# A change to a kernel

A Trainium2 kernel in raw Bass. Each change is traced through the code before it is run; then its result is given, and at the end why.

## The inputs

From the reference program:

~~~python
D_MODEL = 1024
BATCH = 1
SEQ = 256
DEPTH = 2
DEC_BATCH = 1
DEC_SEQ = 64
PAST_LEN = 512
CHUNK = 64
EPS = 1e-6
NEG_INF = -1e30
POOL_WINDOWS = (2, 4, 8, 16)
POOL_GROUPS = 4
POOL_GROUP_DIM = D_MODEL // 8
POOL_WIDTH = POOL_GROUPS * POOL_GROUP_DIM
POOL_HIST = 16 - 1
SWA_HEADS = 8
SWA_KV_HEADS = 2
SWA_HEAD_DIM = 64
SWA_GROUP = SWA_HEADS // SWA_KV_HEADS
SWA_WIDTH = SWA_HEADS * SWA_HEAD_DIM
SWA_KV_WIDTH = SWA_KV_HEADS * SWA_HEAD_DIM
WINDOW = 128
WINDOW_CHUNKS = WINDOW // CHUNK
BAND = WINDOW + CHUNK
NUM_BUCKETS = 32
MAX_DISTANCE = 128
MLA_HEADS = 8
MLA_NOPE_DIM = 64
MLA_ROPE_DIM = 32
MLA_QK_DIM = MLA_NOPE_DIM + MLA_ROPE_DIM
MLA_V_DIM = 64
MLA_Q_LORA = 384
MLA_KV_LORA = 256
MLA_WIDTH = MLA_HEADS * MLA_V_DIM
ROPE_THETA = 10000.0
Q_BLOCK = 128
N_BRANCH = 3
D_FF = -(-8 * D_MODEL // (3 * 256)) * 256
OFF_SWA_Q = POOL_WIDTH
OFF_SWA_K = OFF_SWA_Q + SWA_WIDTH
OFF_SWA_V = OFF_SWA_K + SWA_KV_WIDTH
OFF_MLA_Q = OFF_SWA_V + SWA_KV_WIDTH
~~~

The reference program's inputs, by name, type and shape:

~~~text
x_prompt: float32 [1, 256, 1024]
x_sample: float32 [1, 64, 1024]
cache_mla_latent: float32 [2, 1, 512, 256]
cache_mla_krope: float32 [2, 1, 512, 32]
cache_swa_k: float32 [2, 1, 128, 2, 64]
cache_swa_v: float32 [2, 1, 128, 2, 64]
state_pool: float32 [2, 1, 15, 512]
rel_bias: float32 [32, 8]
norm_mix: float32 [2, 1024]
w_in: float32 [2, 1024, 5024]
pool_w: float32 [2, 4, 128, 128]
pool_scale: float32 [2, 512]
swa_q_norm: float32 [2, 64]
swa_k_norm: float32 [2, 64]
swa_sink: float32 [2, 8]
mla_q_norm: float32 [2, 384]
mla_w_qup: float32 [2, 384, 768]
mla_kv_norm: float32 [2, 256]
mla_w_kvup: float32 [2, 256, 1024]
mla_qk_q_norm: float32 [2, 96]
mla_qk_k_norm: float32 [2, 96]
w_branch_pool: float32 [2, 512, 1024]
w_branch_swa: float32 [2, 512, 1024]
w_branch_mla: float32 [2, 512, 1024]
w_out: float32 [2, 1024, 1024]
norm_ffn: float32 [2, 1024]
w_gate_up: float32 [2, 1024, 5632]
w_down: float32 [2, 2816, 1024]
~~~

## The kernel

This version passes the check below. Parts that the changes do not touch are left out, as marked.

~~~python
import math
from contextlib import ExitStack
import concourse.bass as bass
import numpy as np
from concourse import mybir
F32 = mybir.dt.float32
F32R = mybir.dt.float32r
ALU = mybir.AluOpType
ACT = mybir.ActivationFunctionType
AX = mybir.AxisListType
ds = bass.ds
DEPTH, D, SEQ, DEC, PAST = 2, 1024, 256, 64, 512
T = SEQ + DEC
KC = D // 128
# ... lines 15 to 26 left out
FULLW = HIST + SEQ + HIST + DEC
# ... lines 28 to 53 left out
N_KV, N_Q, N_SWK, NNORM = 0, 1, 2, 3
NSTAT = NNORM + 2
C_MIX, C_FFN, C_PS, C_SWQ, C_SWK, C_MQ, C_MKV, C_GQ, C_GK, C_SINK, NPAR = 0, 8, 16, 20, 21, 22, 25, 27, 28, 29, 33
S_COR, S_EPS, S_OWN, NCS = 384, 448, 450, 452
K_ONES, K_BLK, K_ID, K_TAB, K_COR, K_EPS, K_ROW, K_NEG, NCST = 0, 128, 256, 384, 704, 768, 770, 898, 962
TABLE = ((0, 0, 64, 32), (0, 32, 64, 32), (0, 96, 64, 32), (1, 32, 96, 32),
# ... lines 60 to 64 left out
def fresh(kb):
    return slice(0 if kb < KB - 1 else HALF, 128)
# ... lines 67 to 73 left out
class Signals:
    def __init__(self, sem):
# ... lines 76 to 79 left out
        self.cst_in = sem("cst_in")
        self.rb_in = sem("rb_in")
        self.x_ready = sem("x_ready")
        self.h_high = sem("h_high")
# ... lines 84 to 89 stand in the diff
        self.cache_k = sem("cache_k")
        self.cache_v = sem("cache_v")
        self.cache_hist = sem("cache_hist")
# ... lines 93 to 100 left out
        self.stat_full = sem("stat_full")
# ... lines 102 to 124 left out
        self.q_sum = sem("q_sum")
        self.sq_swk = sem("sq_swk")
# ... lines 127 to 184 left out
def trunk(nc, w_all, x_in, par_in, cst_in, rb_in, oh_in, lat_in, kr_in, swk_in, swv_in, hist_in,
          y_out, lat_out, kr_out, k_out, v_out, pool_out, scratch):
    base = [(nc.sbuf_base + 63) // 64 * 64]
    def at(name, shape, dt, offset):
        return nc.alloc_sbuf_tensor_at(name, shape, dt, offset=offset)
    def size(shape):
        return int(np.prod(shape[1:])) * 4
    def sb(name, shape, dt=F32):
        t = at(name, shape, dt, base[0])
        base[0] += (size(shape) + 31) // 32 * 32
# ... lines 195 to 199 left out
    rW = base[0]
    WH = sb("WH", [128, RING, 1024], F32R)
    WF = at("WF", [128, KC, 64], F32, rW + U_KR % RING * 4096)
    WL = sb("WL", [128, RING, 1024], F32R)
# ... lines 204 to 210 stand in the diff
    par = sb("par", [128, (DEPTH + 1) * NPAR])
    small = sb("small", [128, 32])
    rq = sb("rq", [128, 20])
# ... lines 214 to 216 left out
    r0 = base[0]
    yPH = sb("yPH", [128, 4, T], F32R)
    yPL = sb("yPL", [128, 4, T], F32R)
# ... lines 220 to 225 stand in the diff
    rQ = base[0]
    Q = sb("Q", [ROWS, MH, T])
    rz = base[0]
# ... lines 229 to 231 left out
    base[0] = rz + 10240
# ... lines 233 to 235 left out
    kT = sb("kT", [128, 448])
# ... lines 237 to 248 left out
    r2 = base[0]
# ... lines 250 to 285 left out
    assert o <= nc.sbuf_usable_end and base[0] <= nc.sbuf_usable_end, (o, base[0], nc.sbuf_usable_end)
# ... lines 287 to 290 left out
    fp = at("fp", [128, 2, T], F32, r2 + 8 * T * 4)
    rb = at("rb", [32, 8], F32, rQ + 7 * T * 4)
    onehot = at("onehot", [32, 256], F32, rQ + 7 * T * 4 + 64)
# ... lines 294 to 300 stand in the diff
        return 4 + 2 * (kb % 2)
    def sbank(idx):
        return (2, 2, 2, 3, 0)[idx]
    def home(u):
        r = u % NU
# ... lines 306 to 313 stand in the diff
    eps = cst[:, S_EPS:S_EPS + 1]
    eps64 = cst[:, S_EPS + 1:S_EPS + 2]
    def used(l, u):
# ... lines 317 to 378 left out
    def _(sp):
        lat = lat_in[0:1].rearrange("a p c n -> (a p) c n")
        sp.dma_start(ckv[:, :, T:T + 128], lat[:, :, 0:128]).then_inc(s.cache_lat[0], 16)
        sp.dma_start(raw[:, 0, :], w_all[stored(0)]).then_inc(raw_ready[0], 16)
        sp.dma_start(raw[:, 1, :], w_all[stored(1)]).then_inc(raw_ready[1], 16)
        sp.dma_start(cst[:, K_ID:K_ID + 128], cst_in[:, K_ID:K_ID + 128]).then_inc(s.id_in, 16)
        sp.dma_start(krT[64:96, T:NKEY], kr_in[0:1].rearrange("a p n -> (a p) n")).then_inc(s.cache_kr, 16)
        sp.dma_start(ckv[:, :, T + 128:NKEY], lat[:, :, 128:PAST]).then_inc(s.cache_lat[1], 16)
        sp.dma_start(par[:, 0:DEPTH * NPAR], par_in).then_inc(s.par_in, 16)
        sp.dma_start(X[:, 0:2, :], x_in[:, 0:2, :]).then_inc(s.x_in[0], 16)
        sp.dma_start(raw[:, 2, :], w_all[stored(2)]).then_inc(raw_ready[2], 16)
        sp.dma_start(X[:, 2:4, :], x_in[:, 2:4, :]).then_inc(s.x_in[1], 16)
        sp.dma_start(X[:, 4:8, :], x_in[:, 4:8, :]).then_inc(s.x_in[2], 16)
# ... lines 392 to 398 stand in the diff
        for i in range(1, EARLY):
            for q in range(RING):
                sp.wait_ge(s.split_ready, i * RING + (q - RING + 1) + (i * RING + q in (U_QUP + 4, U_QUP + 5)))
                sp.dma_start(raw[:, q, :], w_all[stored(i * RING + q)]).then_inc(raw_ready[q], 16)
# ... lines 403 to 405 left out
                if 4 <= n < 12:
                    table, row, at_row, rows = TABLE[n - 4]
                    sp.dma_start((cos, sin)[table][row:row + rows, :],
                                 cst_in[at_row:at_row + rows, K_TAB:K_TAB + T]).then_inc(s.tab_in, 16)
                if n < 8:
                    if n == 0:
                        sp.wait_ge(s.brel_copied, 1)
                    sp.dma_start(scratch.rearrange("h (q r) -> h q r", r=257)[n:n + 1, :, 0:255],
# ... lines 414 to 416 left out
                if n == 0:
                    sp.wait_ge(s.brel_out, 128)
                kv, t = divmod(n, 4)
                src = scratch[n, 63:63 + 64 * 256].rearrange("(q r) -> q r", q=64)[:, 0:BAND]
                sp.dma_start(bias[t % 2 * 64:t % 2 * 64 + 64, 2 * kv + t // 2, :], src).then_inc(s.bias_in, 16)
        for l in range(DEPTH):
            if l > 0:
                for u in range(l * NU, l * NU + EARLY * RING):
                    sp.wait_ge(s.split_ready, u - RING + 1 + (u % NU in (U_QUP + 4, U_QUP + 5)))
                    sp.dma_start(raw[:, u % RING, :], w_all[stored(u)]).then_inc(raw_ready[u % RING], 16)
            with sp.Fori(l * NU // RING + EARLY, (l + 1) * NU // RING) as i:
                for q in range(RING):
                    sp.wait_ge(s.split_ready, i * RING + (q - RING + 1))
                    sp.dma_start(raw[:, q, :], w_all[ds(i * RING + q, 1)].rearrange("a p n -> (a p) n")) \
                        .then_inc(raw_ready[q], 16)
        for q in range(LEAD):
            sp.wait_ge(s.split_ready, DEPTH * NU - RING + q + 1)
            sp.dma_start(raw[:, q, :], w_all[DEPTH * NU + q]).then_inc(raw_ready[q], 16)
        for k in range(KC):
            sp.wait_ge(s.x_ready, 16 * DEPTH + k + 1)
            sp.dma_start(y_out[:, k:k + 1, :], X[:, k:k + 1, :]).then_inc(s.y_done, 16)
        sp.wait_ge(s.y_done, 16 * KC)
        sp.wait_ge(s.out_lat, 16 * DEPTH)
        sp.wait_ge(s.out_rest, 5 * 16 * DEPTH)
        sp.wait_ge(s.out_k, 2 * 16 * DEPTH)
    @block.tensor
    def _(pe):
        mm = nc.tensor.matmul
        def products(out, slot, c0, cols, high, low, first, last):
            mm(out, WH[:, slot, c0:c0 + cols], high, start=first, stop=False)
            mm(out, WH[:, slot, c0:c0 + cols], low, start=False, stop=False)
            return mm(out, WL[:, slot, c0:c0 + cols], high, start=False, stop=last)
# ... lines 449 to 466 left out
        def latent_sum(l):
            b = stat_bank(l, N_KV + 1)
            pe.wait_ge(s.kv_sum, l + 1)
            mm(psum[:, b, 0:T], ones, SQ[:, 0, :], start=True, stop=True).then_inc(s.stat_full, 1)
        def two_dense(l, u, banks, ah, al, ready, value, done, between=None, cuts=(0, KC - 1, KC),
                      behind_keys=False):
            for k0, k1 in zip(cuts, cuts[1:]):
                if k1 == KC and between is not None:
                    between()
                for q in range(2):
# ... lines 477 to 480 left out
                    for k in range(k0, k1):
                        if q == 0:
                            pe.wait_ge(ready, value + k + 1)
                        last = products(psum[:, banks[q], 0:T], (u + q) % RING, k * 128, 128, ah[:, k, :], al[:, k, :],
                                        k == 0, k == KC - 1)
                    if k1 == KC:
                        last.then_inc(done, 1)
        def stat_bank(l, idx):
# ... lines 489 to 507 stand in the diff
                pe.wait_ge(s.cache_kr, 16 * l + 16)
            else:
                pe.wait_ge(s.kr_ready, l + 1)
# ... lines 511 to 514 left out
        def rope_columns(l):
            open_tile(l, T_KR)
            pe.wait_ge(s.split_ready, l * NU + U_KR + 1)
            for k in range(KC):
                half = slice(k % 2 * 64, k % 2 * 64 + 64)
                last = mm(psum[half, tbank(T_KR), 0:T], WF[:, k, :], X[:, k, :], start=k < 2, stop=k >= KC - 2)
            last.then_inc(s.tile_full, 1)
        def key_rows(l, kb):
# ... lines 523 to 535 left out
            keys = slice(KEY0[kb], KEY0[kb] + 128)
            wh, wl = (w[:, U_KVK, :].rearrange("k (p c n) -> k c p n", p=4, c=2) for w in (WKH, WKL))
            for c in range(2):
                mm(out, ckvH[:, c, keys], wh[:, c], start=c == 0, stop=False)
                mm(out, ckvL[:, c, keys], wh[:, c], start=False, stop=False)
            if kb == 0:
                pe.wait_ge(s.split_ready, l * NU + U_KVK + 1)
            for c in range(2):
                last = mm(out, ckvH[:, c, keys], wl[:, c], start=False, stop=c == 1)
            last.then_inc(s.kn_full, 1)
        def value_rows(l, kb):
# ... lines 547 to 556 left out
            keys = slice(KEY0[kb], KEY0[kb] + 128)
            for c in range(2):
                mm(out, ckvH[:, c, keys], WKH[:, U_KVV, c * 512:c * 512 + 512], start=c == 0, stop=False)
                mm(out, ckvL[:, c, keys], WKH[:, U_KVV, c * 512:c * 512 + 512], start=False, stop=False)
            if kb == 0:
                pe.wait_ge(s.split_ready, l * NU + U_KVV + 1)
            for c in range(2):
                last = mm(out, ckvH[:, c, keys], WKL[:, U_KVV, c * 512:c * 512 + 512], start=False, stop=c == 1)
            last.then_inc(s.v_full, 1)
        def turn_keys(l, kb):
            pe.wait_ge(s.kn_rope, l * KB + kb + 1)
            pe.wait_ge(s.kn_ready, l * KB + kb + 1)
            for h in range(MH):
# ... lines 570 to 574 left out
                rows = fresh(kb)
# ... lines 576 to 579 left out
        def scores(l, i, part=0):
            if i == 0:
# ... lines 582 to 584 left out
                pe.wait_ge(s.stat_applied, l * NNORM + N_SWK + 1)
# ... lines 586 to 589 left out
            if i < 5:
                k0, nk, _, _, _ = SWA[i]
                for tp in range(2):
                    for h in range(2):
                        for kv in range(2):
                            rows, half = slice(kv * 64, kv * 64 + 64), slice(h * 64, h * 64 + 64)
# ... lines 596 to 623 left out
        def turn(l, i):
# ... lines 625 to 628 left out
            if i < 5:
# ... lines 630 to 633 left out
                if second is not None:
                    flat = Ps[:].rearrange("p t k -> p (t k)")
# ... lines 636 to 644 left out
        def values(l, i):
# ... lines 646 to 653 left out
            if i < 5:
# ... lines 655 to 660 left out
                else:
                    pe.wait_ge(s.pt_copied_act, 7 * l + i - 1)
                    for tp in range(2):
                        rows = slice(tp * 64, tp * 64 + 64)
# ... lines 665 to 672 left out
            else:
# ... lines 674 to 676 left out
                rows = [slice(0, 64), slice(64, 128)]
# ... lines 678 to 685 left out
                for kk in range(5):
                    for hq in range(2):
                        c = 768 + kk * 128 + hq * 64
                        p = PTm[:, c:c + 64] if kk < 4 else pt[:, 0, rows[hq]]
                        last = mm(psum[rows[hq], b, SEQ:T], V[:, (3, 4, 5, 6, 2)[kk], cols[hq]], p,
# ... lines 691 to 715 left out
        for _ in range(WARM):
            mm(psum[:, tbank(3), 0:T], ssum[:, 0:128], ssum[:], start=True, stop=True)
        for l in range(DEPTH):
# ... lines 719 to 725 left out
            if l == 0:
                pe.wait_ge(s.rb_in, 32)
                mm(psum[0:8, 3, 256:512], rb[:], onehot[:], start=True, stop=True).then_inc(s.brel_mm, 1)
# ... lines 729 to 745 left out
                    turn_keys(l, kb - 1)
            for q in range(10):
                dense(l, U_POOL + q, T_POOL + q)
# ... lines 749 to 758 stand in the diff
                t = T_TV + half
                open_tile(l, t)
                for e, c0 in enumerate((VBLK[0:3], VBLK[3:5])[half]):
                    last = nc.tensor.transpose(psum[:, tbank(t), e * 128:e * 128 + 128], vT[:, c0:c0 + 128], ident)
                last.then_inc(s.tile_full, 1)
            pe.wait_ge(s.std_ready, l * NSTAT + NSTAT - 1)
            for tp in range(2):
                pe.wait_ge(s.sq_swq, 4 * l + 2 * tp + 2)
                for i in range(SW_ITEMS):
                    c = 32 + 4 * i + tp
                    for h in range(2):
                        half = slice(h * 64, h * 64 + 64)
                        last = mm(psum[half, 3, c:c + 3:2], sqw[:, tp, i, half], blk[:, 0:65:64], start=True, stop=True)
# ... lines 772 to 791 left out
            for g in range(2):
                gate(l, g)
                for h in range(4 * g, 4 * g + 4, 2):
                    pe.wait_ge(s.sq_mq, 8 * l + h + 2)
                    for b in range(5):
                        c = 5 * (h // 2) + b
                        for hq in range(2):
                            last = mm(psum[hq * 64:hq * 64 + 64, 3, c:c + 1], sqm[:, (h + hq) % 4, b * 64:b * 64 + 64],
# ... lines 800 to 857 left out
    def _(act):
        A = nc.scalar.activation
# ... lines 860 to 885 left out
        def norm_chunk(l, which, k, high=True, square=True):
            if high:
                act.wait_ge(s.x_ready, 16 * l + 8 * which + k + 1)
                A(AH[:, k, :], X[:, k, :], ACT.Copy, scale=col((C_MIX, C_FFN)[which] + k, l)).then_inc(s.h_high, 1)
            if square:
                if k >= 4:
                    act.wait_ge(s.sq_used, 16 * l + 8 * which + k - 3)
                A(SQ[:, k % 4, :], X[:, k, :], ACT.Square).then_inc(s.sq_ready, 1)
# ... lines 894 to 899 left out
        def root(l, n, rows, width, count, e=eps):
            idx = n + 1
            act.wait_ge(s.stat_full, l * NSTAT + idx + 1)
# ... lines 903 to 906 left out
            A(stdk[0:rows, n % 2, 0:width], psum[0:rows, sbank(idx), 0:width], ACT.Sqrt, scale=1.0 / count,
              bias=e[0:rows]).then_inc(s.std_ready, 1)
        def rope_rows(l, part):
# ... lines 910 to 913 left out
            A(krs[:, b0:b1, :], src, ACT.Square).then_inc(s.kr_square, 1)
        def key_square(l, kb):
# ... lines 916 to 918 left out
            A(sqn[:, kb % 2, :], psum[:, kbank(kb), :], ACT.Square).then_inc(s.k_square, 1)
        def value_copy(l, kb):
            rows = fresh(kb)
            act.wait_ge(s.v_full, l * KB + kb + 1)
            nc.scalar.copy(V[rows, VSLOT[kb], :], psum[rows, kbank(kb) + 1, :]).then_inc(s.v_ready, 1)
        def key_root(l, kb):
# ... lines 925 to 927 left out
            A(rk[:, kb, :], ssq[:, kb, :], ACT.Sqrt, scale=1.0 / QK, bias=krm[:, 1, kb:kb + 1]).then_inc(s.k_std, 1)
        def key_columns(l, kb):
            r0 = fresh(kb).start
# ... lines 931 to 942 left out
        def root_stream(l, which):
            idx = 0 if which == 0 else NSTAT - 1
            act.wait_ge(s.stat_full, l * NSTAT + idx + 1)
            A(stdk[:, 0, 0:T], psum[:, sbank(idx), 0:T], ACT.Sqrt, scale=1.0 / D, bias=eps).then_inc(s.std_ready, 1)
        def gate_tanh(l, g):
            act.wait_ge(s.tile_free, l * NT + gate_tile(g) + 1)
            A(G[:, g, :], G[:, g, :], ACT.Tanh, scale=0.5).then_inc(s.gate_ready, 1)
# ... lines 950 to 986 left out
        def ffn_pair(l, j, p, first=False):
            for q in (2 * p, 2 * p + 1):
# ... lines 989 to 996 left out
                if q == 2 * p:
# ... lines 998 to 1000 left out
                    A(fth[:, p, :], fa[:, p, :], ACT.Tanh, scale=0.5).then_inc(s.th_ready, 1)
        act.wait_ge(s.warm_zero, 1)
        A(small[:, 31:32], ssum[:, 0:1], ACT.Sqrt)
# ... lines 1004 to 1009 left out
        for l in range(DEPTH):
# ... lines 1011 to 1046 left out
                    norm_chunk(l, 0, k, high=False)
                    if k == 3:
                        key_columns(l, CACHED - 1)
            else:
# ... lines 1051 to 1057 stand in the diff
            lay = lambda a: a[ds(l, 1)]
            if l > 0:
                act.wait_ge(s.out_k, 2 * 16 * l)
            act.dma_start(kT[:, 256:384], lay(swk_in).rearrange("a p n -> (a p) n")).then_inc(s.cache_k, 16)
            act.wait_ge(s.tile_free, l * NT + T_KV + 2)
            A(SQ[:, 0:2, :], kvr[:], ACT.Square).then_inc(s.sq_kv, 1)
            root(l, N_KV, 128, T, 256)
            high(l, U_POOL)
            act.wait_ge(s.stat_applied, l * NNORM + N_KV + 1)
# ... lines 1067 to 1074 left out
            for kb in range(CACHED, KB):
# ... lines 1076 to 1080 left out
                else:
                    act.wait_ge(s.tile_free, l * NT + T_QL + 3)
                    A(SQ[:, 0:3, :], qlr[:], ACT.Square).then_inc(s.sq_q, 1)
            act.dma_start(full[:, :, HIST + SEQ:2 * HIST + SEQ],
# ... lines 1085 to 1089 left out
            for q in range(10):
# ... lines 1091 to 1093 left out
                if q == 5:
                    act.wait_ge(s.tile_free, l * NT + T_POOL + 4)
                    for e, c0 in ((0, SEQ), (1, HIST + SEQ + DEC)):
                        act.dma_start(pool_out[ds(l * 2 + e, 1)].rearrange("a p g n -> (a p) g n"),
# ... lines 1098 to 1104 stand in the diff
                    act.wait_ge(s.cache_v, 16 * l + 16)
                    for e, c0 in ((0, 128), (1, 320)):
                        act.dma_start(v_out[ds(l * 2 + e, 1)].rearrange("a p n -> (a p) n"),
                                      vT[:, c0:c0 + WINDOW]).then_inc(s.out_rest, 16)
                if q == 0:
                    root(l, N_Q, 128, T, 384)
                if q == 1:
                    act.wait_ge(s.stat_applied, l * NNORM + N_Q + 1)
# ... lines 1113 to 1119 left out
            A(rw[:], psum[:, 3, 32:52], ACT.Sqrt, scale=1.0, bias=eps64).then_inc(s.swq_root, 1)
            for g in range(4):
                act.wait_ge(s.tile_full, l * NT + T_PY + g + 1)
                A(yPH[:, g, :], psum[:, tbank(T_PY + g), 0:T], ACT.Copy, scale=col(C_PS + g, l)).then_inc(s.yp_high, 1)
# ... lines 1124 to 1137 left out
            for g in range(2):
# ... lines 1139 to 1141 left out
                if g == 0:
                    act.wait_ge(s.stat_applied, l * NNORM + N_SWK + 1)
# ... lines 1144 to 1146 left out
                for h in range(4 * g, 4 * g + 4):
# ... lines 1148 to 1150 left out
                    A(sqm[:, h % 4, :], Q[:, h, :], ACT.Square).then_inc(s.sq_mq, 1)
                if g == 0:
                    high(l, U_GATE + g + LEAD)
            act.wait_ge(s.stat_applied, l * NNORM + N_SWK + 1)
            act.wait_ge(s.cache_k, 16 * l + 16)
            for e, c0 in ((0, 128), (1, 320)):
                act.dma_start(k_out[ds(l * 2 + e, 1)].rearrange("a p n -> (a p) n"),
                              kT[:, c0:c0 + WINDOW]).then_inc(s.out_k, 16)
            act.wait_ge(s.mq_stat, 8 * l + 8)
            A(rq[:], psum[:, 3, 0:20], ACT.Sqrt, scale=1.0 / QK, bias=eps).then_inc(s.mq_root, 1)
# ... lines 1161 to 1185 left out
            for r in range(4):
# ... lines 1187 to 1189 left out
                for q in range(2):
                    act.wait_ge(s.tile_free, l * NT + t0 + q + 1)
                    A(gm[:, q, :], gm[:, q, :], ACT.Tanh, scale=0.5).then_inc(s.gate_ready, 1)
                high(l, u0 + 2 + LEAD)
                for q in range(2):
                    m = 2 * r + q
                    act.wait_ge(s.msum_ready, 8 * l + m + 1)
                    A(BH[:, m, :], msum[:, q, :], ACT.Copy, scale=0.5).then_inc(s.m_high, 1)
# ... lines 1198 to 1222 left out
    def _(dve):
        v = nc.vector
        TT, STT = v.tensor_tensor, v.scalar_tensor_tensor
        step = [0]
        def link(l, ins):
            ins.then_inc(s.dve_step, 1)
            step[0] += 1
            dve.wait_ge(s.dve_step, l * DVE_STEPS + step[0])
        def low(l, u):
# ... lines 1232 to 1238 left out
            TT(wl, raw[:, u % RING, :], wh.bitcast(F32), ALU.subtract).then_inc(s.split_ready, 1)
        def cached_low(l, part):
            keys = (slice(T, T + 128), slice(T + 128, NKEY))[part]
            dve.wait_ge(s.ckv_cache_high, 2 * l + part + 1)
            TT(ckvL[:, :, keys], ckv[:, :, keys], ckvH[:, :, keys].bitcast(F32), ALU.subtract).then_inc(s.ckv_ready, 1)
# ... lines 1244 to 1246 left out
        def scaled(l, t, out):
            p = full_tile(l, t)
            TT(out, p[:, 0:T], rstd[:], ALU.mult).then_inc(s.tile_free, 1)
        def norm_low(l, which, k):
            dve.wait_ge(s.h_high, 16 * l + 8 * which + k + 1)
            STT(AL[:, k, :], X[:, k, :], col((C_MIX, C_FFN)[which] + k, l), AH[:, k, :].bitcast(F32),
                ALU.mult, ALU.subtract).then_inc(s.h_ready, 1)
        def stream_rstd(l, which):
            dve.wait_ge(s.std_ready, l * NSTAT + (1 if which == 0 else NSTAT))
            v.reciprocal(rstd[:], stdk[:, 0, 0:T]).then_inc(s.rstd_ready, 1)
            dve.wait_ge(s.rstd_ready, 2 * l + which + 1)
        def recip(l, n, rows, width):
            dve.wait_ge(s.std_ready, l * NSTAT + n + 2)
# ... lines 1260 to 1262 left out
        def rope_mean(l, part):
            b = (slice(0, CACHED), slice(CACHED, KB))[part]
            dve.wait_ge(s.kr_square, 2 * l + part + 1)
            v.tensor_reduce(krm[:, 0, b], krs[:, b, :], AX.X, ALU.add).then_inc(s.kr_sum, 1)
            dve.wait_ge(s.kr_sum, 2 * l + part + 1)
            v.tensor_scalar(krm[:, 1, b], krm[:, 0, b], 1.0 / QK, EPS, ALU.mult, ALU.add).then_inc(s.kr_mean, 1)
# ... lines 1269 to 1282 left out
        def key_columns(l, kb):
            r0 = fresh(kb).start
# ... lines 1285 to 1304 left out
        def gate_out(l, g):
            p = full_tile(l, gate_tile(g))
            TT(G[:, g, :], p[:, 0:T], rstd[:], ALU.mult).then_inc(s.tile_free, 1)
        def softmax_start(l, i):
            dve.wait_ge(s.s_full, l * ITEMS + i + 1)
            if i < 5:
# ... lines 1311 to 1320 left out
                TT(small[:, 8:12], sink, small[:, 24:28], ALU.subtract).then_inc(s.s_sub, 1)
# ... lines 1322 to 1329 left out
        def softmax_end(l, i):
            dve.wait_ge(s.p_ready, l * ITEMS + i + 1)
            if i < 5:
# ... lines 1333 to 1336 left out
                link(l, TT(small[:, 20:24], small[:, 16:20], small[:, 12:16], ALU.add))
                link(l, v.reciprocal(small[:, 20:24], small[:, 20:24]))
                TT(P, P, small[:, 20:24, None].to_broadcast([128, 4, nk]), ALU.mult).then_inc(s.p_norm, 1)
                return
            link(l, v.reciprocal(small[:, 16:21], small[:, 8:13]))
# ... lines 1342 to 1351 left out
        def branch_out(l, b, m):
# ... lines 1353 to 1355 left out
            STT(G_, G_, 1.0, p[:, 0:T], ALU.add, ALU.mult).then_inc(s.tile_free, 1)
        def query_rope(l, r):
# ... lines 1358 to 1360 left out
            for c in range(4):
                src, dst = (slice(32 * b, 32 * b + 32) for b in (c, c ^ 1))
                ins = TT(ssum[dst], p[src, 0:T], sin[src], ALU.mult)
            ins.then_inc(s.q_sine, 1)
            dve.wait_ge(s.q_sine, 2 * l + r + 1)
            link(l, TT(p[:, 0:T], p[:, 0:T], cos, ALU.mult))
            for c in range(2):
                half = slice(64 * c, 64 * c + 64)
                ins = TT(Q[NOPE:ROWS, 4 * r + 2 * c, :], p[half, 0:T], ssum[half], ALU.add)
                ins.then_inc(s.tile_free if c else s.q_turned, 1)
        def ffn_product(l, j, f_off):
# ... lines 1372 to 1374 left out
            STT(fp[:, p, :], fth[:, p, :], 1.0, fab[:, p, :], ALU.add, ALU.mult).then_inc(s.fp_ready, 1)
        def ffn_low(l, j, f_off):
            dve.wait_ge(s.fp_ready, l * FC + j * 2 + (f_off + 1))
            dve.wait_ge(s.act_high, l * FC + j * 2 + (f_off + 1))
            STT(actL[:, ds(j * 2 + f_off, 1), :].rearrange("p a n -> p (a n)"), fp[:, f_off % 2, :], 0.5,
                actH[:, ds(j * 2 + f_off, 1), :].rearrange("p a n -> p (a n)").bitcast(F32),
                ALU.mult, ALU.subtract).then_inc(s.act_ready, 1)
        def ffn_pair(l, j, p, first=False):
# ... lines 1383 to 1385 left out
            for q, out in ((2 * p, fa), (2 * p + 1, fb)):
                u = U_FFN + q + LEAD
                dve.wait_ge(s.high_ready, l * NU + j * 4 + (u + 1))
                TT(WL[:, u % RING, :], raw[:, u % RING, :], WH[:, u % RING, :].bitcast(F32), ALU.subtract) \
                    .then_inc(s.split_ready, 1)
                if first and q == 0:
                    stream_rstd(l, 1)
                dve.wait_ge(s.tile_full, l * NT + j * 4 + (T_FFN + q + 1))
                TT(out[:, p, :], psum[:, tbank(T_FFN + q), 0:T], rstd[:], ALU.mult).then_inc(s.tile_free, 1)
# ... lines 1395 to 1400 stand in the diff
        low(0, U_KVV)
        cached_low(0, 1)
        for l in range(DEPTH):
            step[0] = 0
            dve.wait_ge(s.par_in, 16)
            TT(kgain[0:QK], col(C_GK, l, slice(0, QK)), col(C_GQ, l, slice(0, QK)), ALU.mult)
            for kb in range(CACHED):
                key_scale(l, kb)
                if kb == 0:
                    dve.wait_ge(s.gains_in, 32)
                    TT(kgain[QK:ROWS], gains[QK:ROWS, l, 1:2], gains[QK:ROWS, l, 0:1], ALU.mult).then_inc(s.gains, 1)
# ... lines 1412 to 1430 left out
            TT(WF[:], raw[:, U_KR % RING, :].rearrange("p (k c) -> p k c", k=KC)[:, :, 0:64],
               col(C_MIX, l, n=KC)[:, :, None].to_broadcast([128, KC, 64]), ALU.mult).then_inc(s.split_ready, 1)
            low(l, U_QL)
            low(l, U_QL + 1)
            stream_rstd(l, 0)
# ... lines 1436 to 1442 stand in the diff
            dve.wait_ge(s.tile_free, l * NT + T_KR + 1)
            link(l, TT(krt[64:128, 0, :], krt[64:128, 0, :], rstd[64:128], ALU.mult))
            TT(krt[64:96, 1, :], krt[64:96, 0, :], cos[64:96], ALU.mult)
            link(l, TT(krt[64:96, 2, :], krt[96:128, 0, :], sin[96:128], ALU.mult))
            TT(krT[64:96, 0:T], krt[64:96, 1, :], krt[64:96, 2, :], ALU.add).then_inc(s.kr_ready, 1)
            r = recip(l, N_KV, 128, T)
# ... lines 1449 to 1451 left out
            for c in range(2):
                dve.wait_ge(s.ckv_high, 2 * l + c + 1)
                ins = TT(ckvL[:, c, 0:T], ckv[:, c, 0:T], ckvH[:, c, 0:T].bitcast(F32), ALU.subtract)
# ... lines 1455 to 1462 left out
            for q in range(10):
                if q < 4:
# ... lines 1465 to 1467 left out
                    TT(full[:, q, HIST:HIST + SEQ], p[:, 0:SEQ], rstd[:, 0:SEQ], ALU.mult)
                    TT(full[:, q, 2 * HIST + SEQ:FULLW], p[:, SEQ:T], rstd[:, SEQ:T], ALU.mult) \
                        .then_inc(s.tile_free, 1)
                elif q < 6:
                    out = kT if q == 4 else vT
                    p = full_tile(l, T_POOL + q)
                    TT(out[:, 0:SEQ], p[:, 0:SEQ], rstd[:, 0:SEQ], ALU.mult)
                    TT(out[:, 384:448], p[:, SEQ:T], rstd[:, SEQ:T], ALU.mult).then_inc(s.tile_free, 1)
                else:
                    scaled(l, T_POOL + q, qsr[:, q - 6, :])
                if q == 0:
                    key_columns(l, KB - 1)
                    r = recip(l, N_Q, 128, T)
# ... lines 1481 to 1486 left out
                if 3 <= q < 7:
# ... lines 1488 to 1491 left out
                    ws = (wsum, wsum2)[g % 2][:, g % 2, :]
                    for a, b, n in ((HIST, 0, SEQ), (2 * HIST + SEQ, SEQ, DEC)):
                        ins = STT(tR[:, g % 3, b:b + n], ws[:, a:a + n], 1.0 / POOLS[g], full[:, g, a:a + n],
# ... lines 1495 to 1500 stand in the diff
                    TT(cqL[:], qlr[:], cqH[:].bitcast(F32), ALU.subtract).then_inc(s.cq_ready, 3)
                if 5 <= q < 9:
                    g = q - 5
                    dve.wait_ge(s.d_high, 4 * l + g + 1)
                    TT(dL[:, g, :], tR[:, g % 3, :], dH[:, g, :].bitcast(F32), ALU.subtract).then_inc(s.d_low, 1)
                if q == 8:
                    recip(l, N_SWK, 128, T)
                if q == 9 and l == 0:
                    v.tensor_reduce(rq[:, 0:1], ident[:, 0:64], AX.X, ALU.add).then_inc(s.own_parts, 1)
                    for e in range(2):
                        v.tensor_reduce(rq[:, 1 + e:2 + e],
                                        ident[:, 64:128].rearrange("p (x y m) -> p x y m", x=2, y=2)[:, :, e, :],
                                        AX.XY, ALU.add).then_inc(s.own_parts, 1)
                    dve.wait_ge(s.own_parts, 3)
                    TT(own, rq[:, 1:3], rq[:, 0:1].to_broadcast([128, 2]), ALU.add).then_inc(s.own_ready, 1)
# ... lines 1516 to 1526 left out
            for g in range(4):
                dve.wait_ge(s.yp_high, 4 * l + g + 1)
                STT(yPL[:, g, :], psum[:, tbank(T_PY + g), 0:T], col(C_PS + g, l), yPH[:, g, :].bitcast(F32),
                    ALU.mult, ALU.subtract).then_inc(s.tile_free, 1)
            dve.wait_ge(s.swq_root, l + 1)
            link(l, v.reciprocal(rw[:], rw[:]))
# ... lines 1533 to 1535 left out
            STT(kT[:, 0:SEQ], kT[:, 0:SEQ], col(C_SWK, l), stdk[:, 0, 0:SEQ], ALU.mult, ALU.mult)
            STT(kT[:, 384:448], kT[:, 384:448], col(C_SWK, l), stdk[:, 0, SEQ:T], ALU.mult, ALU.mult) \
# ... lines 1538 to 1540 left out
            for h in range(2):
                for kv in range(2):
                    ins = v.tensor_copy(sink2[h * 64:h * 64 + 64, 2 * kv:2 * kv + 2],
                                        col(C_SINK + h, l, slice(kv * 64, kv * 64 + 64), 3)[:, 0:3:2])
# ... lines 1545 to 1549 left out
            link(l, v.reciprocal(rq[:], rq[:]))
            link(l, v.tensor_scalar(rq[:], rq[:], MSCALE, None, ALU.mult))
# ... lines 1552 to 1573 left out
            for r in range(4):
# ... lines 1575 to 1581 left out
                for q in range(2):
                    p = full_tile(l, t0 + 2 + q)
                    dve.wait_ge(s.gate_ready, 24 * l + 16 + 2 * r + q + 1)
                    STT(mt[:, q, :], gm[:, q, :], 1.0, p[:, 0:T], ALU.add, ALU.mult).then_inc(s.tile_free, 1)
            merged_low(l, 6)
            merged_low(l, 7)
            for m in range(KC):
# ... lines 1589 to 1592 left out
                TT(X[:, m, :], psum[:, m % 4, 0:T], X[:, m, :], ALU.add).then_inc(s.x_ready, 1)
# ... lines 1594 to 1602 left out
            for half in range(2):
# ... lines 1604 to 1609 left out
                for m in range(4):
                    k = 4 * half + m
                    dve.wait_ge(s.down_full, 8 * l + k + 1)
                    TT(X[:, k, :], psum[:, k, 0:T], X[:, k, :], ALU.add).then_inc(s.x_ready, 1)
            assert step[0] == DVE_STEPS, ("DVE_STEPS", step[0])
# ... lines 1615 to 1621 stand in the diff
            pool.wait_ge(s.pool_step, l * POOL_STEPS + step[0])
        def sum_squares(l, which, k0=1, k1=KC):
            c = 16 * l + 8 * which
            for k in range(k0, k1):
                pool.wait_ge(s.sq_ready, c + k + 1)
                if k == 1:
                    g_.tensor_tensor(ssum[:], SQ[:, 0, :], SQ[:, 1, :], ALU.add).then_inc(s.sq_used, 2)
                else:
                    pool.wait_ge(s.sq_used, c + k)
                    g_.tensor_tensor(ssum[:], ssum[:], SQ[:, k % 4, :], ALU.add).then_inc(s.sq_used, 1)
        def low(l, u):
            pool.wait_ge(s.high_ready, l * NU + u + 1)
            if U_QUP <= u < U_QUP + 3:
                for (out, src), (high, _) in zip(qup_pieces(u, raw, WL), qup_pieces(u, raw, WH)):
                    ins = g_.tensor_tensor(out, src, high.bitcast(F32), ALU.subtract)
                ins.then_inc(s.split_ready, 1)
                return
            g_.tensor_tensor(WL[:, u % RING, :], raw[:, u % RING, :], WH[:, u % RING, :].bitcast(F32), ALU.subtract) \
                .then_inc(s.split_ready, 1)
# ... lines 1641 to 1650 stand in the diff
            if kb >= 2:
                pool.wait_ge(s.kt_full, 2 * (l * KB + kb) - 2)
            pool.wait_ge(s.k_recip, l * KB + kb + 1)
            groups = Kn[:, kb % 2, :, :].rearrange("p (i e) (g d) -> p i (e g) d", e=2, d=ROPE // 2)
            scale = rk[:, kb, :].rearrange("p (i e) -> p i e", e=2)
            for a, at_heads in enumerate((slice(4, 16, 11), slice(6, 14, 7))):
                ins = g_.tensor_tensor(groups[:, :, at_heads, :],
# ... lines 1658 to 1660 left out
        for l in range(DEPTH):
            step[0] = 0
            if l > 0:
                pool.wait_ge(s.down_full, 8 * l)
            g_.memset(Kn[:, :, :, NOPE:ROWS], 0.0).then_inc(s.kn_zero, 1)
            pool.wait_ge(s.kn_zero, l + 1)
            for kb in range(CACHED):
                rope_keys(l, kb)
                if l == 0 and kb == 0:
                    pool.wait_ge(s.split_ready, U_KV)
                    low(l, U_KV)
                if l > 0 and kb < 2:
# ... lines 1673 to 1678 stand in the diff
            low(l, U_POOL + 1)
            for kb in range(CACHED, KB):
                rope_keys(l, kb)
# ... lines 1682 to 1685 left out
            g_.memset(full[:, :, 0:HIST], 0.0).then_inc(s.hist_zero, 1)
# ... lines 1687 to 1689 left out
            for g in range(4):
# ... lines 1691 to 1696 left out
                for e in range(g + 1):
# ... lines 1698 to 1700 left out
                    link(l, g_.tensor_tensor(out[:, lo:FULLW], src[:, lo:FULLW], src[:, lo - d:FULLW - d], ALU.add))
                    src = out
                g_.tensor_tensor(src[:, HIST:HIST + 16], src[:, HIST:HIST + 16], cor[:, g, :], ALU.mult) \
# ... lines 1704 to 1707 left out
            for j in range(4):
                for u in range(3):
                    low(l, gate_unit(BR_GATES + j) + u + LEAD)
                for m in (2 * j, 2 * j + 1):
                    pool.wait_ge(s.tile_free, l * NT + branch_tile(1, m) + 1)
                    g_.tensor_tensor(G[:, m, :], G[:, m, :], G[:, 8 + m, :], ALU.add).then_inc(s.gsum_ready, 1)
            for m in range(KC):
                pool.wait_ge(s.tile_free, l * NT + T_MERGE + 4 * (m // 2) + 2 + m % 2 + 1)
                pool.wait_ge(s.gsum_ready, 8 * l + m + 1)
                if m >= 2:
# ... lines 1718 to 1723 stand in the diff
                ab(l, j, 0)
                ab(l, j, 1)
            sum_squares(l + 1, 0, 1, 4)
            assert step[0] == POOL_STEPS, ("POOL_STEPS", step[0])
    ctx.close()
def kernel(x_prompt, x_sample, cache_mla_latent, cache_mla_krope, cache_swa_k, cache_swa_v,
# ... lines 1730 to 1791 left out
    cst = np.zeros((128, NCST), np.float32)
# ... lines 1793 to 1847 left out
~~~

## The check

Each version is built for the chip and then run in the instruction-level simulator with its race detector on. The run must end, and the outputs must be finite and agree with the reference within bounds. A version can fail by a data race, a semaphore race, a deadlock, NaN or inf, wrong values, a read of memory that it has not written, or a refusal by the build. The simulator fills memory that was never written with NaN and refuses most reads of bytes that still belong to an earlier tile.

## Change 1, to the kernel above

~~~diff
--- before.py
+++ after.py
@@ -84,6 +84,10 @@
         self.h_ready = sem("h_ready")
         self.sq_ready = sem("sq_ready")
         self.sq_used = sem("sq_used")
+        self.flat_made = sem("flat_made")
+        self.mix_split = sem("mix_split")
+        self.sum_high = sem("sum_high")
+        self.swk_low = sem("swk_low")
         self.rstd_ready = sem("rstd_ready")
         self.cache_lat = [sem(f"cache_lat{i}") for i in range(2)]
         self.cache_kr = sem("cache_kr")
@@ -204,7 +208,9 @@
     rstd = sb("rstd", [128, T])
     ssum = sb("ssum", [128, T])
     bias = sb("bias", [128, 4, BAND])
+    rC = base[0]
     cst = sb("cst", [128, NCS])
+    flat = at("flat", [128, 256], F32R, rC + K_ONES * 4)
     cos = sb("cos", [128, T])[:, :]
     sin = sb("sin", [128, T])[:, :]
     gains = sb("gains", [128, DEPTH, 2])
@@ -220,6 +226,8 @@
     SQ = at("SQ", [128, 4, T], F32, r0)
     sqw = at("sqw", [128, 2, 5, 128], F32, r0)
     krt = at("krt", [128, 3, T], F32, r0 + 4 * T * 4)
+    sumH = at("sumH", [128, T], F32R, r0 + 4 * T * 4)
+    sumL = at("sumL", [128, T], F32R, r0 + 5 * T * 4)
     r1 = base[0]
     Kt = sb("Kt", [ROWS, MH, NKEY])
     V = sb("V", [128, 7, 512])
@@ -294,7 +302,7 @@
     psum = nc.alloc_psum_tensor("psum", [128, 8, 512], F32)
     s = Signals(nc.alloc_semaphore)
     raw_ready = [nc.alloc_semaphore(f"raw_ready{i}") for i in range(RING)]
-    DVE_STEPS, POOL_STEPS = 43, 11
+    DVE_STEPS, POOL_STEPS = 43, 12
     def tbank(t):
         return 4 + t % 4
     def kbank(kb):
@@ -306,8 +314,8 @@
         return (WKH[:, r, :], WKL[:, r, :]) if r < U_KV else (WH[:, u % RING, :], WL[:, u % RING, :])
     def col(c, l, rows=slice(0, 128), n=1):
         return par[rows, ds(l * NPAR + c, n)]
-    ones = cst[:, K_ONES:K_ONES + 128]
-    blk = cst[:, K_BLK:K_BLK + 128]
+    onesR, blkR = flat[:, 0:128], flat[:, 128:256]
+    ones, blk = onesR.bitcast(F32), blkR.bitcast(F32)
     ident = cst[:, K_ID:K_ID + 128]
     own = cst[:, S_OWN:S_OWN + 2]
     cor = cst[:, S_COR:S_COR + 64].rearrange("p (g c) -> p g c", g=4)
@@ -392,7 +400,6 @@
         sp.dma_start(raw[:, 3, :], w_all[stored(3)]).then_inc(raw_ready[3], 16)
         sp.dma_start(rb[:], rb_in).then_inc(s.rb_in, 16)
         sp.dma_start(onehot[:], oh_in).then_inc(s.rb_in, 16)
-        sp.dma_start(cst[:, 0:K_ID], cst_in[:, 0:K_ID]).then_inc(s.cst_in, 16)
         sp.dma_start(cst[:, S_COR:S_OWN], cst_in[:, K_COR:K_COR + 66]).then_inc(s.cst_in, 16)
         sp.dma_start(cos[64:96, :], cst_in[64:96, K_TAB:K_TAB + T]).then_inc(s.cst_in, 16)
         sp.dma_start(sin[96:128, :], cst_in[96:128, K_TAB:K_TAB + T]).then_inc(s.cst_in, 16)
@@ -489,19 +496,26 @@
             if idx >= 4:
                 pe.wait_ge(s.std_ready, l * NSTAT + idx - 3)
             return sbank(idx)
-        def stat_one(l, n, sem, value, mat, rows, sq, width):
+        def split_sum(b, mat):
+            mm(psum[:, b, 0:T], mat, sumH[:], start=True, stop=False)
+            mm(psum[:, b, 0:T], mat, sumL[:], start=False, stop=True).then_inc(s.stat_full, 1)
+        def stat_one(l, n, sem, value, mat):
             b = stat_bank(l, n + 1)
             pe.wait_ge(sem, value)
-            mm(psum[0:rows, b, 0:width], mat, sq, start=True, stop=True).then_inc(s.stat_full, 1)
+            split_sum(b, mat)
         def stat_mix(l, which):
             b = stat_bank(l, 0 if which == 0 else NSTAT - 1)
-            pe.wait_ge(s.cst_in, 64)
-            direct = 2 if l == which == 0 else 0
-            pe.wait_ge(s.sq_used, 16 * l + 8 * which + 8 - direct)
+            pe.wait_ge(s.flat_made, 5)
+            if l + which > 0:
+                pe.wait_ge(s.mix_split, l + which)
+                split_sum(b, onesR)
+                return
+            direct = 2
+            pe.wait_ge(s.sq_used, KC - direct)
             for n in range(direct):
                 pe.wait_ge(s.sq_ready, KC - direct + n + 1)
                 mm(psum[:, b, 0:T], ones, SQ[:, (KC - direct + n) % 4, :], start=n == 0, stop=False).then_inc(s.sq_used, 1)
-            mm(psum[:, b, 0:T], ones, ssum[:], start=direct == 0, stop=True).then_inc(s.stat_full, 1)
+            mm(psum[:, b, 0:T], ones, ssum[:], start=False, stop=True).then_inc(s.stat_full, 1)
         def turn_rope(l, part):
             if part == 0:
                 pe.wait_ge(s.id_in, 16)
@@ -749,10 +763,10 @@
                 if q == 6:
                     pe.wait_ge(s.kr_square, 2 * l + 2)
                     pe.wait_ge(s.brel_copied, 1)
-                    stat_one(l, N_SWK, s.sq_swk, l + 1, blk, 128, SQ[:, 3, :], T)
+                    stat_one(l, N_SWK, s.swk_low, l + 1, blkR)
                 if q == 0:
                     turn_keys(l, KB - 1)
-                    stat_one(l, N_Q, s.q_sum, l + 1, ones, 128, SQ[:, 0, :], T)
+                    stat_one(l, N_Q, s.q_sum, l + 1, onesR)
             pe.wait_ge(s.tile_free, l * NT + T_SV + 1)
             pe.wait_ge(s.cache_v, 16 * l + 16)
             for half in range(2):
@@ -1051,7 +1065,7 @@
                 key_columns(l, CACHED - 1)
             high(l, U_QL)
             high(l, U_QL + 1)
-            act.wait_ge(s.cst_in, 64)
+            act.wait_ge(s.cst_in, 48)
             root_stream(l, 0)
             rope_half(l)
             high(l, U_QL + 2)
@@ -1098,7 +1112,9 @@
                                       full[:, :, c0:c0 + HIST]).then_inc(s.out_rest, 16)
                     act.wait_ge(s.tile_free, l * NT + T_SK + 1)
                     A(SQ[:, 3, 0:SEQ], kT[:, 0:SEQ], ACT.Square)
-                    A(SQ[:, 3, SEQ:T], kT[:, 384:448], ACT.Square).then_inc(s.sq_swk, 1)
+                    A(SQ[:, 3, SEQ:T], kT[:, 384:448], ACT.Square)
+                    A(sumH[:, 0:SEQ], kT[:, 0:SEQ], ACT.Square)
+                    A(sumH[:, SEQ:T], kT[:, 384:448], ACT.Square).then_inc(s.sq_swk, 1)
                 if q == 6:
                     root(l, N_SWK, 128, T, 64)
                 if q == 7:
@@ -1395,6 +1411,11 @@
                 if q == 2 * p and before:
                     ffn_low(l, j, p - 1)
         v.memset(ssum[:], 0.0).then_inc(s.warm_zero, 1)
+        v.memset(ones, 1.0).then_inc(s.flat_made, 1)
+        for h in range(2):
+            rows = slice(64 * h, 64 * h + 64)
+            v.memset(blk[rows, 64 * h:64 * h + 64], 1.0).then_inc(s.flat_made, 1)
+            v.memset(blk[rows, 64 - 64 * h:128 - 64 * h], 0.0).then_inc(s.flat_made, 1)
         v.memset(par[:, DEPTH * NPAR:(DEPTH + 1) * NPAR], 0.0).then_inc(s.x_ready, KC)
         cached_low(0, 0)
         low(0, U_KVK)
@@ -1436,7 +1457,7 @@
             scaled(l, T_KV, kvr[:, 0, :])
             scaled(l, T_KV + 1, kvr[:, 1, :])
             low(l, U_QL + 2)
-            dve.wait_ge(s.cst_in, 64)
+            dve.wait_ge(s.cst_in, 48)
             p = full_tile(l, T_KR)
             dve.wait_ge(s.kr_half, l + 1)
             TT(krt[64:128, 0, :], p[64:128, 0:T], krt[64:128, 1, :], ALU.add).then_inc(s.tile_free, 1)
@@ -1495,6 +1516,8 @@
                                   ALU.mult, ALU.subtract)
                     ins.then_inc(s.d_ready, 1)
                 if q == 5:
+                    dve.wait_ge(s.sq_swk, l + 1)
+                    TT(sumL[:], SQ[:, 3, :], sumH[:].bitcast(F32), ALU.subtract).then_inc(s.swk_low, 1)
                     v.memset(V[0:HALF, VSLOT[KB - 1], :], 0.0).then_inc(s.pad_rows, 1)
                 if q == 1:
                     dve.wait_ge(s.cq_high, l + 1)
@@ -1615,7 +1638,7 @@
     @block.gpsimd
     def _(pool):
         g_ = nc.gpsimd
-        step = [0]
+        step, highs = [0], [0]
         def link(l, ins):
             ins.then_inc(s.pool_step, 1)
             step[0] += 1
@@ -1641,10 +1664,21 @@
         def ab(l, j, p):
             pool.wait_ge(s.tile_free, l * NT + j * 4 + (T_FFN + 2 * p + 2))
             g_.tensor_tensor(fab[:, p, :], fa[:, p, :], fb[:, p, :], ALU.mult).then_inc(s.ab_ready, 1)
+        def split(a):
+            g_.tensor_copy(sumH[:], a).then_inc(s.sum_high, 1)
+            highs[0] += 1
+            pool.wait_ge(s.sum_high, highs[0])
+            return g_.tensor_tensor(sumL[:], a, sumH[:].bitcast(F32), ALU.subtract)
+        def split_mix(l, which):
+            pool.wait_ge(s.sq_used, 16 * l + 8 * which + 8)
+            pool.wait_ge(s.stat_full, l * NSTAT + (NSTAT - 1 if which else 0))
+            split(ssum[:]).then_inc(s.mix_split, 1)
         def sum_query_squares(l):
             pool.wait_ge(s.sq_q, l + 1)
             link(l, g_.tensor_tensor(SQ[:, 0, :], SQ[:, 0, :], SQ[:, 1, :], ALU.add))
-            g_.tensor_tensor(SQ[:, 0, :], SQ[:, 0, :], SQ[:, 2, :], ALU.add).then_inc(s.q_sum, 1)
+            link(l, g_.tensor_tensor(SQ[:, 0, :], SQ[:, 0, :], SQ[:, 2, :], ALU.add))
+            pool.wait_ge(s.stat_full, l * NSTAT + N_KV + 2)
+            split(SQ[:, 0, :]).then_inc(s.q_sum, 1)
         def rope_keys(l, kb):
             if kb in (0, CACHED):
                 pool.wait_ge(s.kr_rows, 2 * l + (1 if kb == 0 else 2))
@@ -1673,6 +1707,8 @@
                     sum_squares(l, 0, 4 + 2 * kb, 6 + 2 * kb)
             if l == 0:
                 sum_squares(l, 0, 1, KC - 2)
+            else:
+                split_mix(l, 0)
             pool.wait_ge(s.sq_kv, l + 1)
             g_.tensor_tensor(SQ[:, 0, :], SQ[:, 0, :], SQ[:, 1, :], ALU.add).then_inc(s.kv_sum, 1)
             pool.wait_ge(s.split_ready, l * NU + U_POOL + 1)
@@ -1718,6 +1754,7 @@
                     pool.wait_ge(s.m_ready, 8 * l + m - 1)
                 g_.tensor_tensor(msum[:, m % 2, :], mt[:, m % 2, :], G[:, m, :], ALU.add).then_inc(s.msum_ready, 1)
             sum_squares(l, 1)
+            split_mix(l, 1)
             ab(l, 0, 0)
             ab(l, 0, 1)
             with pool.Fori(1, FC // 2) as j:
~~~

### Trace

1. The diff, in order.
- Signals gains `flat_made`, `mix_split`, `sum_high`, `swk_low`.
- `flat` (F32R, 256 columns) is laid over `cst` columns 0 to 255.
- `sumH` and `sumL` are laid at `r0 + 4*T*4` and `r0 + 5*T*4`, over `krt[:, 0]` and `krt[:, 1]`.
- `POOL_STEPS` goes from 11 to 12.
- `ones` and `blk` become F32 views of `flat`.
- SP drops the DMA of `cst[:, 0:K_ID]`.
- PE: `split_sum` runs two F32R matmuls; `stat_one` and `stat_mix` use it; `stat_mix` waits on `mix_split` instead of `sq_used`, except at layer 0, which 0.
- ACT and DVE: `cst_in` waits go from 64 to 48.
- ACT also writes the SWK squares to `sumH`; DVE makes `sumL` from them.
- DVE memsets `ones` and `blk`.
- Pool: `split`, `split_mix`, a longer `sum_query_squares`, and two calls of `split_mix`.

2. Constants. The memsets give `flat_made` 1 + 2*(1+1) = 5, and PE waits for 5. For h = 0, rows 0–63 get ones in columns 0–63 and zeros in 64–127; for h = 1, rows 64–127 get ones in columns 64–127 and zeros in `64 - 64` to `128 - 64`, that is 0–63. All 256 columns of `flat` are written. The fill happens through an F32 view and the F32R matmul reads it; 1.0 and 0.0 are exact. Whether the builder objects to that view is something the Trainium skill does not say.

3. Does the removed DMA leave a `cst_in` count unreachable? The printed DMAs that increment it are now three: the `S_COR` piece, the `cos` piece, the `sin` piece, 3*16 = 48. The two printed waits ask for 48. Any wait by Pool before reading `cor` would be in left-out lines. The printed counts agree. `eps` is in the `S_COR` piece and ACT waits 48 before `root_stream`, so its first printed read is covered.

4. `POOL_STEPS`. The pool window loop links 1+2+3+4 = 10 times, and `sum_query_squares` now links twice: 12. The constant matches.

5. `sum_high`. `highs` runs on over the unrolled layers. Calls in order: layer 0 query (1), mix 0,1 (2), layer 1 mix 1,0 (3), layer 1 query (4), mix 1,1 (5). Each increments by one and waits for its own number. The subtract on Pool therefore follows the completed copy, as a wait on the producer's semaphore requires.

6. The query split. Pool waits `stat_full >= l*5 + N_KV + 2` = 5l + 2, so the mix and KV statistics have been formed, and PE has read the earlier `sumH`. The second `link` covers the `SQ[:, 0, :]` sum before the copy reads it. `q_sum` follows on the subtract, and `stat_one` waits for it with `l + 1`. The `krt` bytes beneath are used by DVE until `kr_ready`; `sq_q` is raised by ACT after `tile_free` at `T_QL + 3`, whose DVE producer is in left-out lines, so this link is not printed in full.

7. The SWK split. ACT at q == 5 writes `sumH` after `root(l, N_Q, ...)` at q == 0, which waited for `stat_full` of the query statistic; PE's reads of the query `sumH` and `sumL` have completed. `sq_swk` sits on the last of ACT's four writes. DVE waits `sq_swk >= l + 1`, writes `sumL`, increments `swk_low`; PE waits `swk_low >= l + 1`. `SQ[:, 3, :] - sumH` is the rounding remainder. That chain closes.

8. The writes of `split_mix`. Pool waits for `sq_used` of `16*l + 8*which + 8`, and `stat_full` of 5l + 4 for which 1, or 5l for which 0. At layer 1, which 0, that is 5, so all layer 0 statistics have been read. The overwrite is safe on the Pool side.

9. The reads of `split_mix`. PE has
`pe.wait_ge(s.mix_split, l + which)`.
Increments of `mix_split`, in Pool's program order: `split_mix(0, 1)` makes it 1; `split_mix(1, 0)`, from the `else` branch, makes it 2; `split_mix(1, 1)` makes it 3. Waits: (0, 1) asks 1, which is right. (1, 0) asks 1 + 0 = 1, where the data for it comes at 2. (1, 1) asks 2, where the data comes at 3.
So at (1, 0) the wait is already met in the middle of layer 0.

10. Question: does some other wait of PE put `split_sum(b, onesR)` at (1, 0) after Pool's copy and subtract? `stat_bank` with idx 0 adds no wait. `flat_made` is long met. The old `sq_used` wait is gone from this branch. The call site is in left-out lines, so the possible sources are tried from Pool's side. To follow the split, PE must depend on something Pool raises at or after it: `sum_high`, used only by Pool in the print; `mix_split`, met too early; then `kv_sum`, and what follows it. Pool reaches `kv_sum` only after `sq_kv`, which ACT raises after `tile_free` for `T_KV`, which DVE raises by `scaled` using `rstd`, which `stream_rstd(l, 0)` makes from `std_ready`, which `root_stream` raises after `stat_full`, from this very matmul. A wait on `kv_sum` or later work before the matmul would thus be a cycle. Pool's `kn_rope` work of the cached blocks precedes the split and orders nothing after it. No order exists.

11. The result at (1, 0): Pool runs `tensor_copy(sumH[:], a)` and the subtract into `sumL` while PE may read both. Engines run in parallel and are ordered only by semaphores, as the architecture page of the Trainium skill states. If PE runs early it reads older bytes under `krt`, or `yPL` contents, giving a wrong mean square as well.

12. At (1, 1) the same: the wait for 2 is met by `split_mix(1, 0)`, while Pool still has to run `sum_squares(1, 1)` and the split. The former wait for 16 + 8 + 8 is gone, so this access is a second instance.

13. Space: `flat`, `sumH`, `sumL` overlay existing tensors and add no bytes. The Pool operands are all SBUF, legal for that engine.

14. Weighing. The unordered read of `sumH` and `sumL` at layer 1 holds on every schedule, since the count is short by one. The race detector is expected to name it before value comparison. Wrong values would be the same fault seen later; the F32 fill of `flat` at build is a lesser, unsupported concern. The forecast is a data race between Pool's split and PE's statistic matmuls.

Verdict before the run: it fails with a data race (chance of passing: 4 in 100).

### Result

The version failed with a data race.

~~~text
RaceCondition: Single-core race (core 0)
READ(sumH_75) without proper synchronization with prior op WRITE(sumH_75) which is Pool instruction #153, but this READ is only synchronized with Pool instructions through #152.
Prior Instruction I-10130 :  PL TensorCopy wait:S[stat_full]>=5 out=[dt.float32r@sumH_75_set:[[320, 128], [1, 320]]] in=[dt.float32@ssum_57_set:[[320, 128], [1, 320]]]  update:S[sum_high]++1
Current Instruction I-3641 :  PE Matmult wait:S[mix_split]>=1 out=[dt.float32@psum_set+1024:[[4096, 128], [1, 320]]] in=[dt.float32r@sumH_75_set:[[320, 128], [1, 320]], dt.float32r@flat_60_set:[[256, 128], [1, 128]]] start_tensor_calc=True stop_tensor_calc=False tile_size=(128, 128) tile_position=(0, 0) 
~~~

## Trying a fix

Step 9 found this fault. The message's `mix_split` >= 1 is PE's wait at (1, 0); Pool's prior copy #153 into `sumH`, behind its own `stat_full` >= 5, belongs to increment 2. Two splits per layer, except the skipped (0, 0), require `2 * l + which`: 1, 2, 3. This also cures (1, 1).

~~~diff
--- before.py
+++ after.py
@@ -508,5 +508,5 @@
             pe.wait_ge(s.flat_made, 5)
             if l + which > 0:
-                pe.wait_ge(s.mix_split, l + which)
+                pe.wait_ge(s.mix_split, 2 * l + which)
                 split_sum(b, onesR)
                 return
~~~

The waits now match increments 1, 2 and 3, each raised after both `sumH` and `sumL` are written. The stronger wait could deadlock if Pool's cached `rope_keys` needed later PE work, but PE is already ordered after Pool instruction #152, directly before the copy, so that is unlikely. At (1, 1) Pool needs only the squares and `stat_full` of 9. A later overlap of `sumH` with `krt`, partly in left-out lines, remains the smaller risk. Chance of passing: 87 in 100.

The patched version passed the check.

The pass confirms the waits 1, 2 and 3 and shows no deadlock; the patched version was not run on a chip. The patch cures the fault, adds no needless order and keeps the whole change. The (1, 1) wait had no run of its own. The forecast's "needs only the squares and `stat_full` of 9" is false: `split` also waits for `sum_high`, and the `msum` loop's waits come earlier in Pool's queue.

## Why change 1 failed

The case turns on one rule, which the message and the code give: a read of what another engine wrote needs a wait, direct or through other engines, that cannot be met before its own producer has written. Before the change, PE waited on `sq_used` with a total that grew with `l` and `which`, so it covered Pool's sums in `ssum`.

A chip would be exposed too: the Trainium skill's architecture overview says engines run in parallel, ordered only by semaphores, and calls unsynchronized access a real hazard. The mean square at layer 1 could then be wrong; not run.

The trace in hindsight. Step 9 decided it, by setting the increments 1, 2, 3 beside the waits 1, 1, 2. Step 12's second instance at (1, 1) follows from the same count; no run shows it failing, and the patched version asks 3 there.

Step 11 is false in "older bytes under `krt`, or `yPL` contents": at (1, 0) the last printed writer of those bytes is `split_mix(0, 1)`, so its sums are the likely stale data, though left-out overlays could differ.

Steps 3, 5, 6 and 10 rested partly on left-out lines. The pass settles, for the simulator, the doubts about F32 memsets read through `flat`, the `cst_in` total of 48 and the `krt` overlay.

To carry over. When a running semaphore replaces another wait, list every increment across layers in order and check that each wait's formula reaches the increment of its own data, or that another wait orders the read after it, especially where the first layer skips one.
